# A change to a kernel

A Trainium2 kernel in raw Bass. Each change is traced through the code before it is run; then its result is given, and at the end why.

## The inputs

From the reference program:

~~~python
D_MODEL = 1024
BATCH = 1
SEQ = 512
DEPTH = 2
CTX_LEN = 256
GRID_W = 64
POOL_WINDOWS = (2, 4, 8, 16)
POOL_GROUPS = len(POOL_WINDOWS)
POOL_GROUP_DIM = D_MODEL // 8
POOL_DIM = POOL_GROUPS * POOL_GROUP_DIM
MLA_HEADS = 8
QK_NOPE = 64
QK_ROPE = 32
V_DIM = 64
Q_LORA = D_MODEL // 4
KV_LORA = D_MODEL // 8
QK_DIM = QK_NOPE + QK_ROPE
KV_OFF = POOL_DIM + Q_LORA
MIX_IN = POOL_DIM + Q_LORA + KV_LORA + QK_ROPE
MIX_OUT = POOL_DIM + MLA_HEADS * V_DIM
ROPE_THETA = 10000.0
Q_BLOCK = 128
CONV_WIDTH = 31
N_EXPERTS = 16
EXPERT_FF = D_MODEL
CAPACITY_FACTOR = 2
EPS = 1e-6
N_EVEN = (DEPTH + 1) // 2
N_ODD = DEPTH // 2
kernel_name = "hybrid_pool_mla_conformer_ecmoe_dit"
_drawn_inputs = setup_inputs
def setup_inputs(seed: int = 0) -> dict:
    key = jax.random.key(seed)
    ks = jax.random.split(key, 32)
    nrm = lambda k, shape, s: jax.random.normal(k, shape, jnp.float32) * s
    D, L = D_MODEL, DEPTH
    return {
        "x": nrm(ks[0], (BATCH, SEQ, D), 1.0),
        "c": nrm(ks[1], (BATCH, D), 1.0),
        "ctx": nrm(ks[2], (BATCH, CTX_LEN, D), 1.0),
        "c_ctx": nrm(ks[3], (D,), 1.0),
        "ada_w": nrm(ks[4], (L, D, 6 * D), 0.5 * D ** -0.5),
        "ada_b": nrm(ks[5], (L, 6 * D), 0.02),
        "norm1_g": 1.0 + nrm(ks[6], (L, D), 0.02),
        "norm2_g": 1.0 + nrm(ks[7], (L, D), 0.02),
        "mix_w_in": nrm(ks[8], (N_EVEN, D, MIX_IN), D ** -0.5),
        "pool_w": nrm(ks[9], (N_EVEN, POOL_GROUPS, POOL_GROUP_DIM, POOL_GROUP_DIM), POOL_GROUP_DIM ** -0.5),
        "pool_scale": 1.0 + nrm(ks[10], (N_EVEN, POOL_DIM), 0.1),
        "q_norm_g": 1.0 + nrm(ks[11], (N_EVEN, Q_LORA), 0.02),
        "kv_norm_g": 1.0 + nrm(ks[12], (N_EVEN, KV_LORA), 0.02),
        "w_uq": nrm(ks[13], (N_EVEN, Q_LORA, MLA_HEADS * QK_DIM), Q_LORA ** -0.5),
        "w_ukv": nrm(ks[14], (N_EVEN, KV_LORA, MLA_HEADS * (QK_NOPE + V_DIM)), KV_LORA ** -0.5),
        "mix_w_out": nrm(ks[15], (N_EVEN, MIX_OUT, D), MIX_OUT ** -0.5),
        "conv_w_pw1": nrm(ks[16], (N_ODD, D, 2 * D), D ** -0.5),
        "conv_b_pw1": nrm(ks[17], (N_ODD, 2 * D), 0.02),
        "conv_w_dw": nrm(ks[18], (N_ODD, CONV_WIDTH, D), CONV_WIDTH ** -0.5),
        "conv_b_dw": nrm(ks[19], (N_ODD, D), 0.02),
        "conv_ln_g": 1.0 + nrm(ks[20], (N_ODD, D), 0.02),
        "conv_ln_b": nrm(ks[21], (N_ODD, D), 0.02),
        "conv_w_pw2": nrm(ks[22], (N_ODD, D, D), D ** -0.5),
        "conv_b_pw2": nrm(ks[23], (N_ODD, D), 0.02),
        "router_w": nrm(ks[24], (L, D, N_EXPERTS), D ** -0.5),
        "exp_wg": nrm(ks[25], (L, N_EXPERTS, D, EXPERT_FF), D ** -0.5),
        "exp_wu": nrm(ks[26], (L, N_EXPERTS, D, EXPERT_FF), D ** -0.5),
        "exp_wd": nrm(ks[27], (L, N_EXPERTS, EXPERT_FF, D), EXPERT_FF ** -0.5),
        "final_g": 1.0 + nrm(ks[28], (D,), 0.02),
    }
def setup_inputs(seed=0):
    import zlib
    import numpy as np
    out = dict(_drawn_inputs(seed))
    spreads = {}
    factors = {'ctx': 6.266,
     'c_ctx': 2.984,
     'norm1_g': 8.0,
     'norm2_g': 6.322,
     'q_norm_g': 8.0,
     'kv_norm_g': 8.0,
     'conv_b_pw1': 28.027,
     'conv_b_dw': 26.583,
     'conv_ln_g': 37.239,
     'conv_ln_b': 53.746,
     'conv_b_pw2': 28.82,
     'final_g': 7.479}
    for name, (base, spread) in spreads.items():
        noise = np.random.default_rng([zlib.crc32(name.encode()), seed]).standard_normal(out[name].shape)
        drawn = base * np.exp(spread * noise) if base else spread * noise
        out[name] = __import__('jax').numpy.asarray(drawn.astype(out[name].dtype))
    for name, factor in factors.items():
        out[name] = (out[name] * factor).astype(out[name].dtype)
    return out
~~~

## The kernel

This version passes the check below. Parts that the changes do not touch are left out, as marked.

~~~python
import concourse.bass as bass
import numpy as np
from concourse import mybir
from contextlib import ExitStack
D = 1024
N = 512
NCTX = 256
T = N // 128
CT = NCTX // 128
KT = T + CT
K8 = D // 128
HEADS = 8
# ... lines 13 to 15 left out
QK = NOPE + ROPE
# ... lines 17 to 19 left out
SECTIONS = 12
EARLY = 4
# ... lines 22 to 25 left out
MIX_IN = POOL + LAT
LROW = QL + KVL + 2 * ROPE
CONVW = 31
HALO = CONVW // 2
EXPERTS = 16
PAIRS = EXPERTS // 2
CAP = 2 * N // EXPERTS
# ... lines 33 to 41 left out
LAT_ORDER = [4, 5, 0, 1, 2, 3]
# ... lines 43 to 62 left out
def conv_tables():
# ... lines 64 to 69 left out
        last = np.cos(angle * ((at[:, None] * nyquist) % 128))
        return even, odd, last
    def packed(at):
        even, odd, last = waves(at)
        return even, np.where(freq == 0, last, odd)
    tab = np.zeros((128, TAB_WORDS))
    for i, (w, t) in enumerate(WINDOW_PARTS):
        first, size = WINDOWS[w]
        at = t * 128 + np.arange(128) - (first - HALO)
# ... lines 79 to 106 left out
MID_SUMMED = {(kind, (t + at[0], at[1]) if kind == "inv" else (t, at[0])): (t, k0, k1)
              for t in (1, 2) for kind, at, k0, k1 in MID_TERMS}
MID_SUMMED.update({("pwg", (0, 0)): (0, 0, 1), ("pwa", (0, 0)): (0, 1, 3), ("pwg", (0, 1)): (0, 3, 5), ("pwa", (0, 1)): (0, 5, 8)})
HOLE_SUMMED = {("hT", (0, 1)): (0, 2)}
HOLE_SUMMED.update({(kind, (t, 1)): (3 * t - 1, 3 * t + 2) for kind in ("mix", "pw2") for t in (1, 2)})
def product_and_route(kind):
    first = "V" if kind == "pw2" else "S"
    o = [(kind, (0, 0), "V"), (kind, (0, 1), "V")]
    if kind == "mix":
        o += conditioning(3)
    for t in range(1, T):
# ... lines 118 to 131 stand in the diff
def conv_items():
    def pair(kind, i):
        return [(kind, (i, 0), "V"), (kind, (i, 1), "V")]
    def turn(t):
        return [("h1T", (t, 0), "V"), ("h1T", (t, 1), "S")]
    def swish(w):
        return [("lnT", (w, 0), "S"), ("lnT", (w, 1), "S")]
    def glu(t, n):
        return ("pwg", (t, n), "V"), ("pwa", (t, n), "V")
    spec = [("spec", (i,), "S") for i in range(3)]
# ... lines 142 to 163 left out
def place(layer, kind, *args):
    return PLACES[(layer == 1, kind, args)]
def banks():
    out, owner = {}, {}
    def take(n, bank):
# ... lines 169 to 190 left out
def drains(engine, through):
    return sum(e == engine for _, _, e in ITEMS[:through + 1])
# ... lines 193 to 208 left out
GRANULE = {name: g for g, name in enumerate(ORDER)}
G_MIXIN, G_MIXOUT, G_PW1, G_PW2 = (GRANULE[(name, 0)] for name in ("mixin", "mixout", "pw1", "pw2"))
# ... lines 211 to 228 left out
        self.eng, self.sem, self.n = eng, sem, 0
# ... lines 230 to 233 left out
def build(nc, x_in, c_in, ctx_in, cctx_in, ada_w, ada_b, norm1_g, norm2_g, mix_w_in, pool_w, pool_scale,
# ... lines 235 to 239 left out
    AX = mybir.AxisListType
    stack = ExitStack()
    with stack:
        def sb(name, shape):
            return stack.enter_context(nc.sbuf_tensor(name, shape, fp32))
        def sem(name):
            return stack.enter_context(nc.semaphore(name))
# ... lines 247 to 249 left out
        hT = sb("hT", [128, K8, N])
        ident = sb("ident", [128, 128])[:, :]
# ... lines 252 to 277 left out
        ARENA = 11498
# ... lines 279 to 281 left out
            def cut(*shape):
                words = 1
                for s in shape:
                    words *= s
                v = arena[:, here[0]:here[0] + words]
                here[0] += words
                assert here[0] <= ARENA, here[0]
                if len(shape) == 2:
                    v = v.rearrange("p (a b) -> p a b", a=shape[0])
                if len(shape) == 3:
                    v = v.rearrange("p (a b c) -> p a b c", a=shape[0], b=shape[1])
                return v
            return cut
        cut = carver(0)
# ... lines 296 to 333 left out
        cut = carver(0)
# ... lines 335 to 339 left out
        token_iota = cut(N)
        spare_work = arena[:, hot.offset:hot.offset + SLOT_WORDS]
        assert token_iota.offset + N == hot.offset + SLOT_WORDS
# ... lines 343 to 358 stand in the diff
        far_best = cut(CAP)
        far_token = cut(CAP)
        take_far = cut(CAP)
        LISTS = 32 + EXPERTS
        assert take_far.offset + CAP <= hot.offset
        cut = carver(0)
# ... lines 365 to 379 left out
        best_at = stack.enter_context(nc.sbuf_tensor("best_at", [128, CAP], mybir.dt.uint32))
        token_at = stack.enter_context(nc.sbuf_tensor("token_at", [128, PAIRS], mybir.dt.uint32))
        gates = sb("gates", [128, CAP])
        token_row = sb("token_row", [128, CAP])
# ... lines 384 to 387 left out
        PS = stack.enter_context(nc.psum_tensor("PS", [128, 8, N], fp32))
        first_bias_in = sem("first_bias_in")
        edges_in, pads_set, pooled = map(sem, ("edges_in", "pads_set", "pooled"))
        pool_rows_in, router_in, early_sum, mix_sum, mid_sum, hole_sum = map(
            sem, ("pool_rows_in", "router_in", "early_sum", "mix_sum", "mid_sum", "hole_sum"))
        cond_in, consts_in, params_in, small_in, attn_w_in = map(
            sem, ("cond_in", "consts_in", "params_in", "small_in", "attn_w_in"))
        x_arrived = [sem(f"x_arrived{t}") for t in range(T)]
        ctx_arrived = [sem(f"ctx_arrived{t}") for t in range(CT)]
        modulated_v, modulated_s = sem("modulated_v"), sem("modulated_s")
        slot_in = [sem(f"slot_in{q}") for q in range(SLOTS)]
        spare_in = [sem(f"spare_in{i}") for i in range(5)]
        moe_used = sem("moe_used")
        ones_set, cond_ready, filled, drained_v, drained_s = map(
            sem, ("ones_set", "cond_ready", "filled", "drained_v", "drained_s"))
        drained = {"V": drained_v, "S": drained_s}
        v_chain, p_chain = sem("v_chain"), sem("p_chain")
        ssq_ready, rstd_ready, xn_ready = map(sem, ("ssq_ready", "rstd_ready", "xn_ready"))
        cols_ready, gates_saved, g1_in, g2_in = map(sem, ("cols_ready", "gates_saved", "g1_in", "g2_in"))
        late_filled, late_rows, late_turned, late_summed, late_added, section_summed = map(
            sem, ("late_filled", "late_rows", "late_turned", "late_summed", "late_added", "section_summed"))
        lat_ssq_ready, lat_rstd_ready = sem("lat_ssq_ready"), sem("lat_rstd_ready")
        q_staged, k_staged, v_staged, q_projected, k_projected, q_nope_done, k_nope_done, q_rope_done = map(
            sem, ("q_staged", "k_staged", "v_staged", "q_projected", "k_projected", "q_nope_done", "k_nope_done",
                  "q_rope_done"))
        max_step, scores_ready, bias_ready, exp_done, recip_done, exp_scaled, pT_ready, pT_drained, o_ready, o_done = map(
            sem, ("max_step", "scores_ready", "bias_ready", "exp_done", "recip_done", "exp_scaled", "pT_ready",
# ... lines 415 to 420 stand in the diff
            sem, ("iota_set", "hot_built", "xs_filled", "xs_drained_v", "xs_drained_s"))
        first_xs_v, first_xs_s, first_rows_used, last_half_done = map(
            sem, ("first_xs_v", "first_xs_s", "first_rows_used", "last_half_done"))
        rows_in = sem("rows_in")
        silu_done, act_done, aT_filled, aT_drained_v, aT_drained_s, y_done, scat_filled, scat_added = map(
            sem, ("silu_done", "act_done", "aT_filled", "aT_drained_v", "aT_drained_s", "y_done", "scat_filled",
                  "scat_added"))
        tables_in, sig_done, ln_stats_done, ln_rstd_done, ln_ready, bias_in, bias_added = map(
            sem, ("tables_in", "sig_done", "ln_stats_done", "ln_rstd_done", "ln_ready", "bias_in", "bias_added"))
        final_in, out_ready, out_done = sem("final_in"), sem("out_ready"), sem("out_done")
# ... lines 431 to 438 left out
        def half_column(rows, k):
            at = D // 2 * (k // 4)
            return rows[:, at + k % 4:at + D // 2:4]
        def slot(g):
            return ring[:, g % SLOTS, :]
        @block.sync
        def _(sp):
            for t in range(T):
                sp.dma_start(x[:, t, :], x_in[0, t * 128:(t + 1) * 128, :]).then_inc(x_arrived[t], 16)
                if t == 0:
                    sp.dma_start(ident, small_tab[:, 0:128]).then_inc(consts_in, 16)
# ... lines 450 to 469 left out
            def load(g, parts):
                if g >= SLOTS:
                    slot_free(g)
                for dst, src in parts:
                    sp.dma_start(dst, src).then_inc(slot_in[g % SLOTS], 16)
            def load_rows(g, section, b):
                l, at = divmod(section, SECTIONS // 2)
# ... lines 477 to 502 left out
            at = 0
# ... lines 504 to 531 left out
            def load_granule(l, j, q, dst, arrived):
                w = (exp_wg, exp_wu, exp_wd)[q // 4]
                src = w[l, :, :, :].rearrange("(g e) (h p i) n -> g p e h (i n)", e=2, h=2, i=4)
# ... lines 535 to 560 left out
            def load_split(l):
                g = GRANULE[(f"moe{l}", SPLIT)]
                rows = exp_split(l).rearrange("p (i n) -> p i n", i=4)
                to = slot(g).rearrange("p (i n) -> p i n", i=4)
# ... lines 565 to 599 left out
            for i in range(1, LATE):
                l, at = divmod(EARLY + i, SECTIONS // 2)
                for b in range(2):
                    sp.wait_ge(late_filled, 2 * i + b - 1)
                    sp.dma_start(late_slot(b), ada_blocks(l)[at, b, :, :, :])\
                      .then_inc(slot_in[(G_LATE + b) % SLOTS], 16)
            for h in range(2):
                g = G_MIXOUT + h
                load(g, [(slot(g).rearrange("p (k n) -> p k n", k=K8),
                          mix_w_out[0, :, h * N:(h + 1) * N].rearrange("(k p) n -> p k n", p=128))])
# ... lines 610 to 615 stand in the diff
            for h in range(2):
# ... lines 617 to 627 stand in the diff
                sp.dma_start(slot(G_MID + b).rearrange("p (k n) -> p k n", k=4), rows[b, :, :, at:at + D])\
                  .then_inc(slot_in[(G_MID + b) % SLOTS], 16)
            for b in range(2):
                slot_free(G_MID + b)
# ... lines 632 to 655 left out
        def _(pe):
            def wait_granule(g):
                pe.wait_ge(slot_in[g % SLOTS], arrivals(g))
            def transpose(o, i, rows=128):
                return nc.tensor.transpose(o, i, ident[0:rows, 0:rows])
            def drained_through(n, engines="VS"):
                for e in engines:
                    if drains(e, n):
                        pe.wait_ge(drained[e], drains(e, n))
# ... lines 665 to 717 left out
            def keep_warm(count):
                for _ in range(count):
                    nc.tensor.matmul(PS[:, 7, :], ones[:, :], x[:, 0, 0:N], start=True, stop=True)
            def fill(n):
# ... lines 722 to 759 left out
                elif kind == "zpool":
                    g = args[0]
                    wait_granule(G_MIXIN + 1)
                    for k in range(4, K8):
                        if g == T - 1:
                            pe.wait_ge((modulated_v, modulated_s)[k % 2], k // 2 + 1)
                        at = (k - 4) * MIX_IN + g * 128
# ... lines 767 to 777 left out
                elif kind == "latT":
# ... lines 779 to 782 left out
                    row = lat[:, LAT_ORDER.index(t) % 2, :]
# ... lines 784 to 793 left out
                elif kind == "value":
                    kt = args[0]
                    drained_through(place(0, "latT", kt - CT if kt >= CT else T + kt), "S")
# ... lines 797 to 804 left out
                elif kind in ("hT", "h1T"):
                    t, half = args
                    if kind == "hT":
                        pe.wait_ge(drained_v, drains("V", place(l, "pw2" if l else "mix", t, half)))
# ... lines 809 to 813 left out
                elif kind == "shift":
                    pe.wait_ge(shift_ready, 1 + l)
                    last = nc.tensor.matmul(B[:, 0:EXPERTS], ones[:, :], shift_sums[:, :], start=True, stop=True)
                elif kind == "score":
                    t = args[0]
                    for k in range(K8):
                        if k % 4 == 0:
                            turned = place(l, "hT", t, k // 4)
                            pe.wait_ge(drained[ITEMS[turned][2]], drains(ITEMS[turned][2], turned))
                        last = nc.tensor.matmul(B[32 * (k % 4):32 * (k % 4) + 32, 0:128], router[:, k, :],
                                                hT[:, k, t * 128:(t + 1) * 128], start=k < 4, stop=k >= 4)
                elif kind == "logit":
                    t = args[0]
# ... lines 827 to 844 stand in the diff
                    for h in range(2):
                        last = nc.tensor.matmul(B[FREQS * h:FREQS * (h + 1), :],
                                                tab[0:CONVW, TAB_SPEC + FREQS * i:TAB_SPEC + FREQS * (i + 1)],
                                                dw_rows[0:CONVW, h * N:(h + 1) * N], start=True, stop=True)
                elif kind in ("pwg", "pwa"):
                    t, c = args
                    drained_through(place(1, "h1T", t, 1))
                    g = G_PW1 + 2 * c + (kind == "pwa")
                    wait_granule(g)
                    w = slot(g).rearrange("p (k c) -> p k c", k=K8)
                    for k in range(K8):
                        last = nc.tensor.matmul(B, hT[:, k, t * 128:(t + 1) * 128], w[:, k, :],
                                                start=k == 0, stop=k == K8 - 1)
                elif kind == "fwd":
                    w, p = args
                    tiles = window_tiles(w)
                    pe.wait_ge(drained_v, drains("V", place(1, "pwa", tiles[-1], 1)))
# ... lines 862 to 866 left out
                elif kind == "inv":
                    w, h = args
                    if h == 0:
                        pe.wait_ge(drained_v, drains("V", place(1, "fwd", w, 1)))
                        beside, other = bank_of(n + 1)
                        pe.wait_ge(drained[ITEMS[other][2]], drains(ITEMS[other][2], other))
# ... lines 873 to 899 left out
            S = [PS[:, 2 * b:2 * b + 2, :].rearrange("p a b -> p (a b)") for b in range(2)]
# ... lines 901 to 918 left out
            def score(h, odd, qt):
# ... lines 920 to 1103 left out
            def pair(l, j):
# ... lines 1105 to 1131 left out
                if last_pair:
                    for i in range(2 * T):
                        if l == 0 and i == 6:
                            fill(IN_L1)
                            fill(IN_L1 + 1)
                        scatter_part(g, i)
# ... lines 1138 to 1144 stand in the diff
            drained_through(IN_L1 - 1)
            mixture(0)
            for n in range(IN_L1 + 2, len(ITEMS)):
                if ITEMS[n][0] == "score" and ITEMS[n][1][0] < T - 1:
# ... lines 1149 to 1153 left out
        def _(act_e):
            sc = nc.scalar
            def kept_tile(t):
                return PS[:, 2 * t - 4:2 * t - 2, :].rearrange("p a b -> p (a b)")
            def square(m, source, junk):
                sc.activation(junk, source, ACT.Square, accum_out=ssq[:, m:m + 1]).then_inc(ssq_ready, 1)
# ... lines 1160 to 1167 left out
            def drain(n):
# ... lines 1169 to 1171 left out
                if engine == "S":
                    act_e.wait_ge(filled, n + 1)
                    if drains("S", n - 1):
                        act_e.wait_ge(drained_s, drains("S", n - 1))
                if kind == "zlat":
                    t = args[0]
                    act_e.wait_ge(filled, n + 1)
# ... lines 1179 to 1181 left out
                    if t < T:
                        sc.activation(lat_junk[:, 0:QL], B[:, 0:QL], ACT.Square, accum_out=lat_ssq[:, t, 0:1])
                        off = QL
                    sc.activation(lat_junk2, B[:, off:off + KVL], ACT.Square, accum_out=lat_ssq[:, t, 1:2])\
                      .then_inc(lat_ssq_ready, 1)
                    return
                if kind in ("mix", "pw2") and args[1] == 1:
                    t = args[0]
                    act_e.wait_ge(drained_v, drains("V", n))
                    m = NORM[("n2", l)] + t
                    if t >= 2:
                        act_e.wait_ge(xn_saved[t % 2], 8 * T * l + 16)
                    square(m, x[:, t, :], xn[:, t % 2, :])
                    return
# ... lines 1196 to 1202 stand in the diff
                if kind == "pwg":
                    t, c = args
                    act_e.wait_ge(drained_v, drains("V", n))
                    sig = ada_rows[:, c, :]
                    sc.activation(sig, sig, ACT.Sigmoid).then_inc(sig_done, 1)
                    return
                if (kind, args) in (("sel", (2, 1)), ("sel", (MIDDLE[0], 1)), ("sel", (HOLES[1], 1))):
                    act_e.wait_ge(drained_v, drains("V", n))
                    save_gate(*{2: (0, 2), MIDDLE[0]: (1, 2), HOLES[1]: (1, 5)}[args[0]])
                    return
                if kind == "sel" and args[0] == 0:
                    half = args[1]
                    act_e.wait_ge(drained_v, drains("V", n))
                    act_e.wait_ge(drained_s, drains("S", n))
# ... lines 1217 to 1242 left out
                elif kind == "latT":
# ... lines 1244 to 1249 left out
                    at = (t - T if t >= T else CT + t) * 128
                    sc.activation(kvT[:, at:at + 128], B[:, 256:384], ACT.Copy, scale=kvg[:, 0:1])
                    last = sc.activation(kT[64:128, at:at + 128], B[0:64, 384:512], ACT.Copy)
                elif kind == "poolw":
                    last = sc.activation(catT[:, args[0], :], B, ACT.Copy, scale=pscale[:, args[0]:args[0] + 1])
                elif kind == "value":
                    last = sc.activation(values[:, args[0], :], B, ACT.Copy)
                elif kind in ("hT", "h1T"):
                    t, half = args
                    if kind == "hT":
                        last = sc.activation(hT[:, 4 * half:4 * half + 4, t * 128:(t + 1) * 128],
                                             B.rearrange("p (k n) -> p k n", k=4), ACT.Copy)
                    else:
                        act_e.wait_ge(cols_ready, 1)
                        for i in range(4):
                            k = 4 * half + i
# ... lines 1266 to 1273 stand in the diff
                    last = sc.activation(spectra[:, args[0], :], B, ACT.Copy)
                elif kind == "lnT":
                    w, i = args
                    first, size = WINDOWS[w]
                    for q in range(4):
                        k = 4 * i + q
                        last = sc.activation(hT[:, k, first:first + size], B[:, 128 * q:128 * q + size], ACT.Silu,
                                             bias=lnb[:, k:k + 1], scale=lng[:, k:k + 1])
                last.then_inc(drained_s, 1)
# ... lines 1283 to 1296 left out
            S = [PS[:, 2 * b:2 * b + 2, :].rearrange("p a b -> p (a b)") for b in range(2)]
            def queries(h):
# ... lines 1299 to 1301 left out
                sc.activation(qT[0:NOPE, :], PS[0:NOPE, 7, :], ACT.Copy).then_inc(q_nope_done, 1)
# ... lines 1303 to 1352 left out
            def gathered(l, g):
                act_e.wait_ge(xs_filled, g * 2 + 2)
                bank = 5 if isinstance(g, int) and g == PAIRS * l else 1
                for i in range(4):
                    k = 4 + i
                    last = sc.activation(xsT[:, k, :], PS[:, bank, i * 128:(i + 1) * 128], ACT.Identity,
                                         bias=cols[:, l, 3, 0, k:k + 1], scale=amp[:, l, 1, 0, k:k + 1])
# ... lines 1360 to 1393 left out
        def _(dve):
            v = nc.vector
            chain = Chain(dve, v_chain)
            def normalise(m, dst, src):
                dve.wait_ge(rstd_ready, m + 1)
                v.tensor_scalar(dst, src, rstd[:, m:m + 1], None, ALU.mult).then_inc(xn_ready, 1)
# ... lines 1400 to 1415 left out
            def residual(l, t, half, B):
                if t == 0 and half == 0:
                    dve.wait_ge(g1_in, 16 * (l + 1))
                chain(v.tensor_tensor(B, B, g1_row[:, half * N:(half + 1) * N], ALU.mult))
                if l:
                    dve.wait_ge(bias_added, t + 1)
                v.tensor_tensor(x[:, t, half * N:(half + 1) * N], x[:, t, half * N:(half + 1) * N], B, ALU.add)\
                 .then_inc(drained_v, 1)
            def fold_router(l):
                dve.wait_ge(router_in, 32 * (l + 1))
                r = router[:, :, 0:EXPERTS]
                chain(v.tensor_tensor(shift_parts[:, :, :], r, cols[:, l, 3, 0, :].unsqueeze(2).to_broadcast([128, K8, EXPERTS]),
                                      ALU.mult))
# ... lines 1429 to 1438 stand in the diff
                    if r == rounds - 3:
                        v.tensor_copy(ranked_mark[:, :], minus_half[:, :]).then_inc(ranked, 1)
                    rest = left[r % 2][0:LISTS, :]
                    if r < rounds - 1:
# ... lines 1443 to 1463 stand in the diff
            def summed_terms(rows, granule, done, base, k0, k1):
                for k in range(k0, k1):
                    g = GRANULE[granule] + k // 4
                    if k % 4 == 0:
                        dve.wait_ge(slot_in[g % SLOTS], arrivals(g))
                    w = slot(g)[:, k % 4 * D:(k % 4 + 1) * D]
                    if k == 0:
                        v.tensor_scalar(rows, w, cond[:, k, 0:1], None, ALU.mult).then_inc(done, 1)
                    else:
                        dve.wait_ge(done, base + k)
                        v.scalar_tensor_tensor(rows, w, cond[:, k, 0:1], rows, ALU.mult, ALU.add).then_inc(done, 1)
            def hole_terms(l, k0, k1):
                summed_terms(g2_row[:, :], ("hole", 2 * l), hole_sum, K8 * l, k0, k1)
            def early_terms(k0, k1):
                if k0 == 0:
                    dve.wait_ge(cond_ready, 2)
                    dve.wait_ge(filled, place(0, "sel", 0, 1) + 1)
# ... lines 1481 to 1485 left out
            def middle_terms(i, k0, k1):
                if i and k0 == 0:
                    dve.wait_ge(filled, place(1, "sel", MIDDLE[i - 1], 1) + 1)
                for k in range(k0, k1):
# ... lines 1490 to 1493 left out
                    if k == 0:
                        v.tensor_scalar(g2_row[:, :], w, cond[:, k, 0:1], None, ALU.mult).then_inc(mid_sum, 1)
# ... lines 1496 to 1499 left out
            def window_means(g):
# ... lines 1501 to 1509 left out
                while step < width:
                    length -= step
                    to = partial[:, (step.bit_length() + 1) % 2, 0:length]
# ... lines 1513 to 1519 left out
                v.scalar_tensor_tensor(diffT[:, g, :], sums, 1.0 / width, u[:, 8:8 + N], ALU.mult, ALU.subtract)                 .then_inc(pooled, 1)
            def first_section(n, s, half, B):
                ks = slice(4 * half, 4 * half + 4)
                if s == 1:
                    dve.wait_ge(first_bias_in, 16 * 3)
                    section_sum(s, half, B).then_inc(drained_v, 1)
# ... lines 1526 to 1529 left out
                v.scalar_tensor_tensor(amp[:, 0, 0, :, ks], cols[:, 0, 1, :, ks], 1.0,
                                       ng[:, 0, 0, ks].unsqueeze(1).to_broadcast([128, 2, 4]), ALU.add, ALU.mult)\
                 .then_inc(drained_v, 1)
                dve.wait_ge(drained_v, drains("V", n))
                for k in (4 * half, 4 * half + 2):
                    v.tensor_scalar(hT[:, k, :], hT[:, k, :], amp[:, 0, 0, 0, k:k + 1], cols[:, 0, 0, 0, k:k + 1],
                                    ALU.mult, ALU.add).then_inc(modulated_v, 1)
# ... lines 1537 to 1540 left out
                for k in (0, 1, 4, 5):
                    v.tensor_scalar(hcT[:, k, :], hcT[:, k, :], amp[:, 0, 0, 1, k:k + 1], cols[:, 0, 0, 1, k:k + 1],
                                    ALU.mult, ALU.add).then_inc(modulated_v, 1)
            def drain(n):
                l = int(n >= IN_L1)
                kind, args, engine = ITEMS[n]
# ... lines 1547 to 1553 stand in the diff
                    last = v.tensor_copy(vecT[:, :], B[:, 0:VEC_ROWS])
                elif kind == "sel":
                    s, half = args
                    if s < 2:
                        first_section(n, s, half, B)
                        return
                    if half == 0:
                        section_total(s, 0, B).then_inc(drained_v, 1)
                        return
                    chain(section_total(s, 1, B))
                    if s == 2:
                        dve.wait_ge(small_in, 16 * 13)
                    section_bias(s, 1).then_inc(drained_v, 1)
                    dve.wait_ge(drained_v, drains("V", n))
# ... lines 1568 to 1578 left out
                elif kind == "zlat":
                    t = args[0]
                    seq = LAT_ORDER.index(t)
                    row = lat[:, seq % 2, :]
                    dve.wait_ge(lat_rstd_ready, seq + 1)
                    if seq >= 2:
                        dve.wait_ge(filled, place(0, "latT", LAT_ORDER[seq - 2]) + 1)
# ... lines 1586 to 1613 left out
                elif kind == "hT":
                    t, half = args
                    last = v.tensor_copy(hT[:, 4 * half:4 * half + 4, t * 128:(t + 1) * 128],
                                         B.rearrange("p (k n) -> p k n", k=4))
                elif kind == "h1T":
                    t, half = args
                    for i in range(4):
                        k = 4 * half + i
                        last = v.tensor_scalar(hT[:, k, t * 128:(t + 1) * 128], B[:, i * 128:(i + 1) * 128],
# ... lines 1623 to 1631 stand in the diff
                elif kind == "logit":
                    t = args[0]
                    m = NORM[("n2", l)] + t
# ... lines 1635 to 1651 stand in the diff
                elif kind == "pwg":
                    t, c = args
                    if args == (0, 0):
                        dve.wait_ge(filled, place(1, "spec", 2) + 1)
                    last = v.tensor_tensor(ada_rows[:, c, :], B, pw1_rows[:, 1, c * N:(c + 1) * N], ALU.add)
                elif kind == "pwa":
                    t, c = args
                    u = xn[:, t, c * N:(c + 1) * N]
                    chain(v.tensor_tensor(u, B, pw1_rows[:, 0, c * N:(c + 1) * N], ALU.add))
                    dve.wait_ge(sig_done, 2 * t + c + 1)
                    last = v.tensor_tensor(u, u, ada_rows[:, c, :], ALU.mult)
                elif kind == "fwd":
                    w, p = args
                    if p == 0 and w:
                        dve.wait_ge(filled, place(1, "inv", w - 1, 1) + 1)
                    elif p == 0:
                        dve.wait_ge(drained_s, drains("S", place(1, "spec", 2)))
# ... lines 1669 to 1674 left out
                elif kind == "inv":
                    w, h = args
                    size = WINDOWS[w][1]
                    if w >= 2:
                        dve.wait_ge(filled, place(1, "lnT", w - 2, 1) + 1)
# ... lines 1680 to 1684 left out
                    v.bn_stats(ln_stats[0:size, h, :], y[:, h * N:(h + 1) * N]).then_inc(drained_v, 1)
                    if h == 1:
                        dve.wait_ge(drained_v, drains("V", n))
# ... lines 1688 to 1710 left out
            S = [PS[:, 2 * b:2 * b + 2, :].rearrange("p a b -> p (a b)") for b in range(2)]
# ... lines 1712 to 1856 left out
        def _(pool):
            p = nc.gpsimd
            chain = Chain(pool, p_chain)
# ... lines 1860 to 1867 left out
            for i in range(2):
                for at in (0, 8 + N):
                    p.memset(u_padded[:, i, at:at + 8], 0.0).then_inc(pads_set, 1)
# ... lines 1871 to 1879 left out
            def stage_queries(h):
# ... lines 1881 to 1883 left out
                for half in range(2):
                    for axis in range(2):
                        to = QK + axis * 16 + half * 8
# ... lines 1887 to 1893 left out
            def stage_two_heads(j):
# ... lines 1895 to 1899 left out
                if isinstance(j, int):
                    pool.wait_ge(drained_v, drains("V", len(L0) - 1))
                    pool.wait_ge(drained_s, drains("S", len(L0) - 1))
# ... lines 1903 to 1906 left out
            stage_two_heads(0)
            with pool.Fori(1, HEADS // 2, 1) as j:
                stage_two_heads(j)
# ... lines 1910 to 1916 stand in the diff
                    p.indirect_dma_start(xs_rows, None, xn_dram[l],
                                         bass.IndirectOffsetOnAxis(ap=token_at[:, j:j + 1], axis=0))                     .then_inc(rows_in, 16)
                    if j == 1:
# ... lines 1920 to 1928 left out
            chain(p.tensor_tensor(bias_row, bias_row, g1_row[:, :], ALU.mult))
            pool.wait_ge(xn_ready, NORM[("n1", 1)] + T)
            for t in range(T):
                p.tensor_tensor(x[:, t, :], x[:, t, :], bias_row, ALU.add).then_inc(bias_added, 1)
# ... lines 1933 to 1982 left out
    arrays, args = {}, []
# ... lines 1984 to 1990 left out
~~~

## The check

Each version is built for the chip and then run in the instruction-level simulator with its race detector on. The run must end, and the outputs must be finite and agree with the reference within bounds. A version can fail by a data race, a semaphore race, a deadlock, NaN or inf, wrong values, a read of memory that it has not written, or a refusal by the build. The simulator fills memory that was never written with NaN and refuses most reads of bytes that still belong to an earlier tile.

## Change 1, to the kernel above

~~~diff
--- before.py
+++ after.py
@@ -118,14 +118,12 @@
         o += [(kind, (t, 0), "V")]
         if t == 1:
             o += [("hT", (0, 0), first), ("shift", (), "V")]
-        if t == T - 1:
-            o += [("affT", (0,), "S")]
         o += [("hT", (t - 1, 1), "V")]
         if t == T - 1:
             o += conditioning(HOLES[kind == "pw2"])
         o += [("score", (t - 1,), "S"), ("hT", (t, 0), "S"), ("logit", (t - 1,), "V")]
         o += [(kind, (t, 1), "V")]
-    o += [("hT", (T - 1, 1), "V"), ("score", (T - 1,), "S"), ("logit", (T - 1,), "V"), ("affT", (1,), "V")]
+    o += [("hT", (T - 1, 1), "V"), ("score", (T - 1,), "S"), ("logit", (T - 1,), "V"), ("affT", (), "V")]
     return o + [("slotT", (), "V")]
 def mix_items():
     return product_and_route("mix")
@@ -343,16 +341,15 @@
         spare = [cut(SLOT_WORDS), hT[:, :, :].rearrange("p a b -> p (a b)")]
         spare_parts = (xn_flat[:, 2 * D:4 * D], cut(2 * D))
         spare_once = (g1_row[:, :], ada_rows[:, :, :].rearrange("p a b -> p (a b)"), xn_flat[:, D:2 * D], g2_row[:, :])
-        ROUTE = ARENA - 224
+        ROUTE = ARENA - 160
         assert spare_parts[1].offset + 2 * D <= arena[:, ROUTE:].offset
         cut = carver(ROUTE)
-        aff = cut(T, EXPERTS)
         shifted = cut(T, EXPERTS)
         aff_cols = cut(3, T)
         gate_col = cut(PAIRS)
         token_col = cut(PAIRS)
         cut = carver(0)
-        affT = cut(N // 2)
+        aff = cut(T, 32)
         left = [cut(N // 2), cut(N // 2)]
         scores_t = left[0].rearrange("p (a n) -> p a n", a=2)
         best = cut(CAP)
@@ -415,6 +412,7 @@
                   "pT_drained", "o_ready", "o_done"))
         odd_keys_set = sem("odd_keys_set")
         aff_exp_done, aff_ready, slots_ready = map(sem, ("aff_exp_done", "aff_ready", "slots_ready"))
+        gates_ready, tokens_turned, tokens_set = map(sem, ("gates_ready", "tokens_turned", "tokens_set"))
         shift_ready, ranked = sem("shift_ready"), sem("ranked")
         xn_saved = [sem("xn_saved_even"), sem("xn_saved_odd")]
         iota_set, hot_built, xs_filled, xs_drained_v, xs_drained_s = map(
@@ -610,6 +608,12 @@
             for b in range(2):
                 load_rows(GRANULE[("hole", b)], HOLES[0], b)
             load_experts(0)
+            def load_pw1(q):
+                g = G_PW1 + q
+                src = pw1[0, :, :].rearrange("(a p i) (h n c) -> h n a p i c", a=2, i=4, h=2, n=2)
+                load(g, [(slot(g).rearrange("p (a i c) -> p a i c", a=2, i=4)[:, a, :, :], src[1 - q % 2, q // 2, a, :, :, :])
+                         for a in range(2)])
+            load_pw1(0)
             sp.dma_start(tab, nc.inline_tensor(conv_tables(), "conv_tables").ap()).then_inc(tables_in, 16)
             sp.wait_ge(moe_used, LAST_SPARED + 1)
             sp.dma_start(dw_rows[0:CONVW, :], w_dw[0, :, :]).then_inc(tables_in, 16)
@@ -617,11 +621,8 @@
                 sp.dma_start(pw1_rows[:, h, :], b_pw1[0, h * D:(h + 1) * D].unsqueeze(0).to_broadcast([128, D]))\
                   .then_inc(tables_in, 16)
             sp.dma_start(dwb_row, b_dw[0, :].unsqueeze(0).to_broadcast([128, D])).then_inc(tables_in, 16)
-            for q in range(4):
-                g = G_PW1 + q
-                src = pw1[0, :, :].rearrange("(a p i) (h n c) -> h n a p i c", a=2, i=4, h=2, n=2)
-                load(g, [(slot(g).rearrange("p (a i c) -> p a i c", a=2, i=4)[:, a, :, :], src[1 - q % 2, q // 2, a, :, :, :])
-                         for a in range(2)])
+            for q in range(1, 4):
+                load_pw1(q)
             def load_middle(i, b):
                 rows = ada_w[1, :, :].rearrange("(p h k) n -> h p k n", h=2, k=4)
                 at = (MIDDLE[i] - SECTIONS // 2) * D
@@ -827,18 +828,26 @@
                     pe.wait_ge(drained_s, drains("S", place(l, "score", t)))
                     last = nc.tensor.matmul(B[:, 0:EXPERTS], scores_t[:, t % 2, :], expert_sum[:, :], start=True, stop=True)
                 elif kind == "affT":
-                    pe.wait_ge(aff_ready, T * l + 2 * args[0] + 2)
-                    for i in range(2):
-                        last = transpose(B[0:EXPERTS, i * 128:(i + 1) * 128], aff[:, 2 * args[0] + i, :])
+                    for t in range(T):
+                        pe.wait_ge(aff_ready, (T + 1) * l + t + 2)
+                        r = 32 * (t // 2)
+                        last = nc.tensor.matmul(B[r:r + 32, t % 2 * 128:(t % 2 + 1) * 128],
+                                                aff[:, t, :], ident, start=True, stop=True)
                 elif kind == "slotT":
                     keep_warm(5)
                     pe.wait_ge(ranked, 1 + l)
                     keep_warm(2)
-                    pe.wait_ge(slots_ready, 1 + l)
-                    for i, row in enumerate((token_row, gates)):
-                        for e in range(2):
-                            last = nc.tensor.matmul(B[64 * e:64 * e + 64, i * PAIRS:(i + 1) * PAIRS], row[0:EXPERTS, :],
-                                                    ident[0:EXPERTS, e:EXPERTS:2], start=True, stop=True)
+                    pe.wait_ge(slots_ready, 2 * (1 + l))
+                    for e in range(2):
+                        at = B[64 * e:64 * e + 64, 0:PAIRS]
+                        nc.tensor.matmul(at, token_row[0:EXPERTS, :], ident[0:EXPERTS, e:EXPERTS:2], start=True, stop=False)
+                        last = nc.tensor.matmul(at, far_token[0:EXPERTS, :], ident[0:EXPERTS, e:EXPERTS:2],
+                                                start=False, stop=True)
+                    last.then_inc(tokens_turned, 1)
+                    pe.wait_ge(gates_ready, 1 + l)
+                    for e in range(2):
+                        last = nc.tensor.matmul(B[64 * e:64 * e + 64, PAIRS:2 * PAIRS], gates[0:EXPERTS, :],
+                                                ident[0:EXPERTS, e:EXPERTS:2], start=True, stop=True)
                 elif kind == "spec":
                     i = args[0]
                     pe.wait_ge(tables_in, 16 * 5)
@@ -1138,7 +1147,7 @@
                     if l == 0:
                         pe.wait_ge(scat_added, g * 8 + 8)
             def mixture(l):
-                keep_warm(3)
+                keep_warm(2)
                 turn_rows(l, 0)
                 for j in range(PAIRS):
                     pair(l, j)
@@ -1196,7 +1205,7 @@
                 if kind == "logit":
                     t = args[0]
                     act_e.wait_ge(drained_v, drains("V", n))
-                    sc.activation(shifted[:, t, :], shifted[:, t, :], ACT.Exp, accum_out=aff_cols[:, 1, t:t + 1])\
+                    sc.activation(shifted[:, t, :], shifted[:, t, :], ACT.Exp, bias=aff_cols[:, 0, t:t + 1], accum_out=aff_cols[:, 1, t:t + 1])\
                       .then_inc(aff_exp_done, 1)
                     save_rows(l, t)
                     return
@@ -1266,8 +1275,6 @@
                             last = sc.activation(hT[:, k, t * 128:(t + 1) * 128], B[:, i * 128:(i + 1) * 128],
                                                  ACT.Identity, bias=cols[:, 1, 0, 0, k:k + 1],
                                                  scale=amp[:, 1, 0, 0, k:k + 1])
-                elif kind == "affT":
-                    last = sc.activation(affT[0:EXPERTS, :], B[0:EXPERTS, 0:N // 2], ACT.Copy)
                 elif kind == "score":
                     last = sc.activation(scores_t[:, args[0] % 2, :], B[:, 0:128], ACT.Copy)
                 elif kind == "spec":
@@ -1429,10 +1436,9 @@
                 v.tensor_tensor(r, r, amp[:, l, 1, 0, :].unsqueeze(2).to_broadcast([128, K8, EXPERTS]), ALU.mult)
                 v.tensor_reduce(shift_sums[:, :], shift_parts[:, :, :].rearrange("p k e -> p e k"), AX.X, ALU.add)\
                  .then_inc(shift_ready, 1)
-            def choose(l):
-                dve.wait_ge(drained_s, drains("S", place(l, "affT", 0)))
+            def choose(l, B):
                 rounds = CAP // 8
-                src = affT[0:LISTS, :]
+                src = B[0:LISTS, 0:N // 2]
                 for r in range(rounds):
                     top = best[0:LISTS, 8 * r:8 * r + 8]
                     chain(v.max(top, src))
@@ -1443,21 +1449,19 @@
                         v.match_replace(rest, top, src, -1.0).then_inc(v_chain, 1)
                     else:
                         v.tensor_copy(far_best[0:EXPERTS, :], best[32:LISTS, ::-1]).then_inc(v_chain, 1)
-                    v.max_index(best_at[0:LISTS, 8 * r:8 * r + 8], top, src).then_inc(v_chain, 1)
-                    chain.n += 2
+                    v.max_index(best_at[0:LISTS, 8 * r:8 * r + 8], top, src).then_inc(v_chain if r else drained_v, 1)
+                    chain.n += 2 if r else 1
                     dve.wait_ge(v_chain, chain.n)
                     src = rest
                 near_best, near_at = best[0:EXPERTS, :], best_at[0:EXPERTS, :]
                 far, take, to = far_token[0:EXPERTS, :], take_far[0:EXPERTS, :], token_row[0:EXPERTS, :]
                 v.tensor_tensor(take, far_best[0:EXPERTS, :], near_best, ALU.is_gt).then_inc(v_chain, 1)
                 v.tensor_scalar(far, best_at[32:LISTS, ::-1], float(N // 2), None, ALU.add).then_inc(v_chain, 1)
-                v.tensor_copy(to, near_at).then_inc(v_chain, 1)
-                v.tensor_tensor(gates[0:EXPERTS, :], far_best[0:EXPERTS, :], near_best, ALU.max).then_inc(v_chain, 1)
-                chain.n += 4
+                chain.n += 2
                 dve.wait_ge(v_chain, chain.n)
-                chain(v.tensor_tensor(far, far, to, ALU.subtract))
-                chain(v.tensor_tensor(far, far, take, ALU.mult))
-                v.tensor_tensor(to, to, far, ALU.add).then_inc(slots_ready, 1)
+                v.scalar_tensor_tensor(to, take, 0.0, near_at, ALU.is_equal, ALU.mult).then_inc(slots_ready, 1)
+                v.tensor_tensor(far, far, take, ALU.mult).then_inc(slots_ready, 1)
+                v.tensor_tensor(gates[0:EXPERTS, :], far_best[0:EXPERTS, :], near_best, ALU.max).then_inc(gates_ready, 1)
             def section_total(n, half, B):
                 return v.tensor_reduce(section_cols(n)[:, 0, 4 * half:4 * half + 4],
                                        B.rearrange("p (k n) -> p k n", k=4), AX.X, ALU.add)
@@ -1547,7 +1551,10 @@
                 B = PS[:, bank_of(n)[0], :]
                 if engine != "V":
                     return
-                dve.wait_ge(filled, n + 1)
+                if kind == "slotT":
+                    dve.wait_ge(tokens_turned, 1 + l)
+                else:
+                    dve.wait_ge(filled, n + 1)
                 if n:
                     dve.wait_ge(drained_v, drains("V", n - 1))
                 if kind == "params":
@@ -1623,9 +1630,7 @@
                                                amp[:, 1, 0, 0, k:k + 1], cols[:, 1, 0, 0, k:k + 1],
                                                ALU.mult, ALU.add)
                 elif kind == "affT":
-                    v.tensor_copy(affT[32:LISTS, :], B[0:EXPERTS, 0:N // 2]).then_inc(drained_v, 1)
-                    dve.wait_ge(drained_v, drains("V", n))
-                    choose(l)
+                    choose(l, B)
                     return
                 elif kind == "shift":
                     last = v.tensor_copy(shift_row[:, :], B[:, 0:EXPERTS])
@@ -1635,17 +1640,18 @@
                     dve.wait_ge(rstd_ready, m + 1)
                     chain(v.scalar_tensor_tensor(shifted[:, t, :], B[:, 0:EXPERTS], rstd[:, m:m + 1], shift_row[:, :],
                                                  ALU.mult, ALU.add))
-                    chain(v.reduce_max(aff_cols[:, 0, t:t + 1], shifted[:, t, :], AX.X))
-                    v.tensor_scalar(shifted[:, t, :], shifted[:, t, :], aff_cols[:, 0, t:t + 1], None, ALU.subtract)\
-                     .then_inc(drained_v, 1)
+                    v.reduce_max(aff_cols[:, 0, t:t + 1], shifted[:, t, :], AX.X, negate=True).then_inc(drained_v, 1)
+                    if t == 0:
+                        v.memset(aff[:, :, EXPERTS:], 0.0).then_inc(aff_ready, 1)
                     dve.wait_ge(aff_exp_done, T * l + t + 1)
                     chain(v.reciprocal(aff_cols[:, 2, t:t + 1], aff_cols[:, 1, t:t + 1]))
-                    v.tensor_scalar(aff[:, t, :], shifted[:, t, :], aff_cols[:, 2, t:t + 1], None, ALU.mult)\
+                    v.tensor_scalar(aff[:, t, 0:EXPERTS], shifted[:, t, :], aff_cols[:, 2, t:t + 1], None, ALU.mult)\
                      .then_inc(aff_ready, 1)
                     normalise(m, xn[:, t % 2, :], x[:, t, :])
                     return
                 elif kind == "slotT":
-                    v.tensor_copy(token_at[:, :], B[:, 0:PAIRS])
+                    v.tensor_copy(token_at[:, :], B[:, 0:PAIRS]).then_inc(tokens_set, 1)
+                    dve.wait_ge(filled, n + 1)
                     v.tensor_copy(token_col, B[:, 0:PAIRS])
                     v.tensor_copy(gate_col, B[:, PAIRS:2 * PAIRS]).then_inc(drained_v, 1)
                     return
@@ -1910,7 +1916,7 @@
             def gather_rows(l):
                 for saved in xn_saved:
                     pool.wait_ge(saved, 8 * T * (l + 1))
-                pool.wait_ge(drained_v, drains("V", place(l, "slotT")))
+                pool.wait_ge(tokens_set, 1 + l)
                 for j in range(PAIRS):
                     if j >= 1:
                         pool.wait_ge(xs_filled, 2 * (PAIRS * l + j))
~~~

### Trace

1. Hunks in order.
 - Item list: two `affT` items become one V item with args `()`.
 - Carving: ROUTE shrinks from 224 to 160 words. `aff` moves to arena offset 0 as (T,32), `affT` goes, and `left`, `best`, `far_*` slide down 128 words.
 - Semaphores: `gates_ready`, `tokens_turned`, `tokens_set` are added.
 - SP: the first PW1 granule load moves ahead of the `tab` load.
 - PE: `affT` becomes four identity matmuls. `slotT` sums two lists, then turns gates separately. `keep_warm(3)` becomes 2.
 - ACT: Exp takes a bias, and the `affT` copy goes.
 - DVE: `choose` reads PSUM, the merge is shorter, and the `slotT`, `logit` and `affT` drains change.
 - Pool: the gather waits on `tokens_set`.

2. Space. Route words are shifted 64, aff_cols 12, gate_col 8 and token_col 8, which is 92 of 160. `shifted` stays at ARENA-160, where it stood after the 64 words of the old `aff`. At the low end, aff 128 + left 512 = 640 replaces 256 + 512 = 768, so `take_far.offset + CAP <= hot.offset` is only easier to meet.

3. Earlier write to arena words 0..255. These words were first written by the drain of `affT(0)`, placed after `(kind,(3,0))`. Now `aff` is written at logit 0 and `scores_t` (words 128..383) at score 0. Is an older tenant still live? The old drain already preceded the fill of `(kind,(3,1))`, so the source of that product could not lie there. Attention and the windows come before score 0 and logit 0. The other carvings are left out, and no printed line reads those words in between.

4. `aff` pads and counts. `v.memset(aff[:, :, EXPERTS:], 0.0)` at t=0 of each layer writes columns 16..31 of all four tiles, with one `aff_ready`. Each t then adds one, so a layer gives 5. PE waits for `(T + 1) * l + t + 2`:
 - l=0: t=0 waits for 2 (memset plus tile 0), t=3 for 5.
 - l=1: t=0 waits for 7, after 5+2.
 All 32 stationary columns are therefore written before they are read.

5. `affT` matmuls. Tiles 0 and 1 write partitions 0..31, columns 0..127 and 128..255. Tiles 2 and 3 write partitions 32..63. Each has start=True. The second start in a quadrant clears bits but not data, and nothing accumulates. `choose` reads rows 0..47: 0..15 near, 16..31 zeros from the pads, 32..47 far. All are defined.

6. Softmax. `reduce_max(..., negate=True)` stores -max, and `drained_v` follows. ACT waits for that count, then computes Exp(shifted - max) with the bias per partition. `shifted` was completed through `chain` before the reduction. The algebra is that of the removed subtraction. The Trainium skill does not say whether the builder takes `negate`.

7. `choose`. In round 0, max, match_replace and max_index take B; only one tensor input is in PSUM. match_replace adds to `v_chain` and max_index adds to `drained_v`, so `chain.n += 1` agrees. Round 1 has `src = rest`, so `drained_v` falls after the last PSUM read. One `drained_v` for one V item keeps `drains` exact. Columns 0..7 of `best_at` are read only after waits on later DVE instructions. The skill describes this queue as strict FIFO, and later-round waits stand between.

8. Merge. `to = (take == 0) * near_at` and `far = (at + 256) * take`, so their sum is the chosen token. `take` and `far` are waited for with `chain.n += 2`. PE waits for `slots_ready` 2, then 4. The pair start=True, start=False adds in place, on partitions 0..63 and then 64..127. Integers up to 511 are exact. `far_token` replaces nothing else that PE reads.

9. `slotT` split. Tokens go to columns 0..7 and `tokens_turned` rises. PE waits for `gates_ready`, already coming, and writes columns 8..15 of the same bank. DVE meanwhile waits for `tokens_turned` and reads columns 0..7. Does anything order that read with the gate matmuls? No printed line does. The PSUM page of the Trainium skill makes a simultaneous write and read in one bank and quadrant a collision, disjoint columns included. The bytes differ, so there is no overlapping-byte race. Whether the two coincide depends on semaphore latency against two 8-column matmuls. Clearing bits there changes no data. This is a possible fault, not a certain one.

10. The rest of that drain. `token_col` and `gate_col` follow `filled, n + 1`, after both gate matmuls. `drained_v` comes last, still once.

11. Pool's weaker wait. `tokens_set` comes after the token copy, itself issued behind the DVE merge. PE's reads of both lists ended at `tokens_turned`. The gate matmuls still to run read `gates`, a buffer of its own, which the row DMAs do not write. Could row turning overwrite the `slotT` bank early? `drained_through(IN_L1 - 1)` stands before `mixture(0)` and covers it. The layer 1 counterpart is left out, as is any later Pool read of `token_col`.

12. SP move. `load_pw1(0)` still follows the expert loads and precedes q=1..3, so per-slot arrival order holds. `tab` is now issued behind a slot-free wait met by expert matmuls. Its first reader waits for `tables_in`, in layer 1, so no cycle closes.

13. Weighing. Counts, values, initialisation and space all close. The riskiest access is DVE's `token_at` copy beside the gate matmuls in one bank. It touches disjoint columns, and the data are complete at `tokens_turned`. `dve.wait_ge(filled, n + 1)` orders the gate read. A bank conflict there is the main alternative, then an unseen tenant of arena words 0..255. The forecast is a pass, with real doubt over that bank.

Verdict before the run: it passes the check (chance of passing: 62 in 100).

### Result

The version failed with a data race.

~~~text
PsumBankConflict: PSUM bank conflict (core 0): DVE READ(PS) and the earlier PE WRITE(PS) both use PSUM bank 2, partitions 0-31, and nothing orders them: the earlier instruction is PE instruction #830 and engine DVE is only synchronized with PE instructions through #829.
Prior Instruction I-1895 :  PE Matmult wait:S[gates_ready]>=1 out=[dt.float32@PS_set+1032:[[4096, 64], [1, 8]]] in=[dt.float32@ident_set:[[128, 16], [2, 8]], dt.float32@gates_set:[[64, 16], [1, 64]]] start_tensor_calc=True stop_tensor_calc=True tile_size=(32, 64) tile_position=(0, 0) 
Current Instruction I-6509 : DVE TensorCopy wait:S[drained_v]>=44 out=[dt.uint32@token_at_set:[[8, 128], [1, 8]]] in=[dt.float32@PS_set+1024:[[4096, 128], [1, 8]]]  update:S[tokens_set]++1
~~~

## Trying a fix

Step 9 found it: PE #830, the first gate `nc.tensor.matmul`, writes columns 8..15 of bank 2 while the DVE copy into `token_at` reads columns 0..7, synchronized only through #829. The gate matmuls must also wait for `tokens_set`; both layers share the line.

~~~diff
--- before.py
+++ after.py
@@ -846,4 +846,5 @@
                     last.then_inc(tokens_turned, 1)
                     pe.wait_ge(gates_ready, 1 + l)
+                    pe.wait_ge(tokens_set, 1 + l)
                     for e in range(2):
                         last = nc.tensor.matmul(B[64 * e:64 * e + 64, PAIRS:2 * PAIRS], gates[0:EXPERTS, :],
~~~

The `token_at` copy completes before either gate matmul, and the later copies already wait for `filled`. DVE needs only `tokens_turned` to raise `tokens_set`, so no cycle arises, and each layer adds one, matching `1 + l`. No space changes. The remaining risk is a hidden fault: Pool's earlier start against `token_col` or `gate_col` in left-out code, or an unseen tenant of the low arena words. A pass is more likely than not. Chance of passing: 72 in 100.

The patched version passed the check.

The run confirms that with `pe.wait_ge(tokens_set, 1 + l)` no conflict is left that the check reports; the patched version was not run on a chip. The patch cures the fault and keeps Pool's early start. It gives up the overlap of the gate matmuls with the `token_at` copy; giving the gates a bank of their own would be another mend, if one is free at that point, which the printed lines do not show. "DVE needs only `tokens_turned`" leaves out its `drained_v` wait, which covers earlier items and closes no cycle.

## Why change 1 failed

The deciding rule, in the message and the PSUM page of the Trainium skill, is bank × quadrant, not address. Before the change, DVE's `filled` wait stood behind all the `slotT` matmuls and ahead of every copy. The skill page says such a coincidence raises PSUM_COLLISION and that colliding readers mostly get wrong data, so a run on a chip would be exposed to both whenever the two accesses overlap; how often they would has not been measured.

The trace in hindsight. Step 9 found the pair and went wrong in weighing it: "This is a possible fault, not a certain one." It assumed that the result depends on whether the two accesses coincide. The check runs a race detector, which, as the message words it, asks whether anything orders them. Step 9 had already answered that "No printed line does" and had cited the bank and quadrant rule, so the fault was there to report whatever the timing.

Step 13 repeats the mistake: "`dve.wait_ge(filled, n + 1)` orders the gate read" is true of the `gate_col` copy but says nothing of the `token_at` copy printed in front of that wait. "Counts, values, initialisation and space all close" was no answer to an open ordering question.

The printed order of `last.then_inc(tokens_turned, 1)`, `pe.wait_ge(gates_ready, 1 + l)` and DVE's wait for `tokens_turned` was enough to forecast a failure. The other doubt in step 13, an unseen tenant of arena words 0..255, is not borne out: the patched version leaves that carving as the change made it, and it passes.

To carry over. When a change releases a reader of a PSUM bank before the last matmul into that bank, check that a wait orders the read against every later matmul in the same bank and quadrant, disjoint columns included. An unordered pair there is a failure under the race detector, whatever the likely timing.
